# A change to a kernel

A Trainium2 kernel in Tile for eight cores. Each change is traced through the code before it is run; then its result is given, and at the end why.

## The inputs

From the reference program:

~~~python
D_MODEL = 1024
BATCH = 1
SEQ = 2048
DEPTH = 1
PLE_DIM = 256
RWKV_HEADS = 8
RWKV_HEAD_DIM = 64
RWKV_WIDTH = RWKV_HEADS * RWKV_HEAD_DIM
DECAY_LORA = 64
AAA_LORA = 64
MV_LORA = 32
GATE_LORA = 128
LNX_EPS = 64e-5
SWA_Q_HEADS = 8
SWA_KV_HEADS = 2
SWA_HEAD_DIM = 64
SWA_GROUP = SWA_Q_HEADS // SWA_KV_HEADS
SWA_WIDTH = SWA_Q_HEADS * SWA_HEAD_DIM
SWA_KV_WIDTH = SWA_KV_HEADS * SWA_HEAD_DIM
WINDOW = 128
BLOCK = 128
ATTN_SCALE = 1.0 / math.sqrt(SWA_HEAD_DIM)
REL_BUCKETS = 32
REL_MAX_DIST = 128
MIX_WIDTH = RWKV_WIDTH + SWA_WIDTH
D_FF = 4 * D_MODEL
NORM_EPS = 1e-6
RWKV_COLS = 3 * RWKV_WIDTH + DECAY_LORA + AAA_LORA + GATE_LORA
SWA_COLS = SWA_WIDTH + 2 * SWA_KV_WIDTH
IN_COLS = RWKV_COLS + SWA_COLS
kernel_name = "hymba_rwkv7_swa_sink_hybrid"
_drawn_inputs = setup_float32
def setup_float32(seed: int = 0) -> dict:
    key = jax.random.key(0)
    ks = iter(jax.random.split(key, 40))
    f32 = jnp.float32
    def nrm(shape, scale):
        return jax.random.normal(next(ks), shape, f32) * scale
    def gain(shape):
        return 1.0 + nrm(shape, 0.05)
    L, Lm1 = DEPTH, DEPTH - 1
    return {
        "x": nrm((BATCH, SEQ, D_MODEL), 1.0),
        "p": nrm((DEPTH, BATCH, SEQ, PLE_DIM), 1.0),
        "norm_mix_g": gain((L, D_MODEL)),
        "w_in": nrm((L, D_MODEL, IN_COLS), D_MODEL ** -0.5),
        "mu_shift": jax.random.uniform(next(ks), (L, RWKV_COLS), f32),
        "w0": jax.random.uniform(next(ks), (L, RWKV_WIDTH), f32, -5.0, 0.0),
        "w_up": nrm((L, DECAY_LORA, RWKV_WIDTH), 0.1),
        "a0": nrm((L, RWKV_WIDTH), 0.1),
        "a_up": nrm((L, AAA_LORA, RWKV_WIDTH), 0.5 * AAA_LORA ** -0.5),
        "g_up": nrm((L, GATE_LORA, RWKV_WIDTH), GATE_LORA ** -0.5),
        "vres_down": nrm((Lm1, D_MODEL, MV_LORA), D_MODEL ** -0.5),
        "mu_vres": jax.random.uniform(next(ks), (Lm1, MV_LORA), f32),
        "v0": 1.0 + nrm((Lm1, RWKV_WIDTH), 0.1),
        "vres_up": nrm((Lm1, MV_LORA, RWKV_WIDTH), 0.5 * MV_LORA ** -0.5),
        "k_k": 0.85 + nrm((L, RWKV_WIDTH), 0.05),
        "k_a": 1.0 + nrm((L, RWKV_WIDTH), 0.05),
        "r_k": nrm((L, RWKV_HEADS, RWKV_HEAD_DIM), 0.1),
        "lnx_g": gain((L, RWKV_WIDTH)),
        "lnx_b": nrm((L, RWKV_WIDTH), 0.01),
        "sinks": nrm((L, SWA_Q_HEADS), 1.0),
        "rel_bias": nrm((REL_BUCKETS, SWA_Q_HEADS), 0.5),
        "w_out": nrm((L, MIX_WIDTH, D_MODEL), MIX_WIDTH ** -0.5),
        "norm_mlp_g": gain((L, D_MODEL)),
        "w_ff_up": nrm((L, D_MODEL, D_FF), D_MODEL ** -0.5),
        "w_ff_down": nrm((L, D_FF, D_MODEL), D_FF ** -0.5),
        "ple_proj": nrm((L, PLE_DIM, D_MODEL), PLE_DIM ** -0.5),
        "ple_norm_g": gain((L, D_MODEL)),
        "ple_gate": nrm((L, D_MODEL, D_MODEL), D_MODEL ** -0.5),
        "final_norm_g": gain((D_MODEL,)),
    }
def setup_float32(seed=0):
    import zlib
    import numpy as np
    out = dict(_drawn_inputs(seed))
    spreads = {}
    factors = {'w_up': 3.183,
     'a0': 3.799,
     'k_k': 14.715,
     'k_a': 2.73,
     'lnx_g': 3.455,
     'lnx_b': 30.276,
     'sinks': 8.0,
     'ple_norm_g': 3.36,
     'rel_bias': 3.228}
    for name, (base, spread) in spreads.items():
        noise = np.random.default_rng([zlib.crc32(name.encode()), seed]).standard_normal(out[name].shape)
        drawn = base * np.exp(spread * noise) if base else spread * noise
        out[name] = __import__('jax').numpy.asarray(drawn.astype(out[name].dtype))
    for name, factor in factors.items():
        out[name] = (out[name] * factor).astype(out[name].dtype)
    return out
def setup_inputs():
    return {k: jnp.asarray(v).astype(jnp.bfloat16) for k, v in setup_float32(0).items()}
~~~

## The kernel

This version passes the check below. Parts that the changes do not touch are left out, as marked.

~~~python
import math
from contextlib import ExitStack
import ml_dtypes
import numpy as np
import concourse.bass as bass
from concourse import mybir
F32 = mybir.dt.float32
BF = mybir.dt.bfloat16
ACT = mybir.ActivationFunctionType
OP = mybir.AluOpType
AX = mybir.AxisListType
GROUPS = [list(range(8))]
# ... lines 13 to 16 left out
def _constants():
# ... lines 18 to 20 left out
    ident = np.eye(128)
    center = ident - same64 / 64.0
# ... lines 23 to 39 left out
    flag = np.zeros((8, 2), np.float32)
    flag[1:, 0] = 1.0
    flag[0, 1] = NEG
    return big.astype(ml_dtypes.bfloat16), hot2.astype(ml_dtypes.bfloat16), flag
def kernel(tc, ins, outs):
# ... lines 45 to 50 left out
    pid = nc.sync.partition_id()
    V, S, G, PE = nc.vector, nc.scalar, nc.gpsimd, nc.tensor
# ... lines 53 to 60 left out
    ):
        pools = {}
        def bank(name="b", dt=F32, tag=None):
            tag, bufs = pools[tag or pools["tag"]]
            return pools["pool"].tile([128, 512] if dt == F32 else [128, 1024], dt, name=name, tag=tag, bufs=bufs)
# ... lines 66 to 68 left out
        rp = rwx.enter_context(tc.sbuf_pool(name="rw", bufs=1))
        pools["pool"] = rwx.enter_context(tc.psum_pool(name="ps1", bufs=1))
        pools.update(prep=("prep", 2), sol=("sol", 4), swa=("swa", 2))
        slx = ExitStack()
# ... lines 73 to 79 stand in the diff
        mmk, ndk, adk, aok, scanm, flip = cb[:, 384:512], cb[:, 512:640], cb[:, 640:768], cb[:, 768:896], cb[:, 896:1152], cb[:, 1152:1280]
        flag = kp.tile([128, 2], F32, name="flag")
        pr = kp.tile([58, 128], BF, name="pr")
# ... lines 83 to 85 left out
        for nm, n in rows:
# ... lines 87 to 94 left out
        wtiles = [wp.tile([128, 8, 512], BF, name=f"win{i}", tag="w8k") for i in range(5)]
        order = [1536, 0, 512, 1024, 256, 768, 1280, 2304, 1792, 2048]
        wcol = {}
        win_d = ins["w_in"][0].rearrange("(k p) c -> p k c", p=128)
        def load_win(gi):
            c = order[gi]
            t = wtiles[gi // 2][:, :, (gi % 2) * 256 : (gi % 2) * 256 + 256]
# ... lines 102 to 108 stand in the diff
        snk = rp.tile([128, 8], BF, name="snk")
        pin = rp.tile([128, 2, 256], BF, name="pin")
        gple = rp.tile([128, 1024], BF, name="gple")
        gfin = kp.tile([128, 1024], BF, name="gfin")
        wple = rp.tile([128, 2, 1024], BF, name="wple")
# ... lines 114 to 120 stand in the diff
        row(S, "w0")
        nc.sync.dma_start(out=flag[:], in_=flag_d[bass.ds(pid, 1), :].to_broadcast([128, 2]))
        row(G, "a0")
        row(G, "k_k")
        row(G, "k_a")
        row(G, "r_k")
        load_win(0)
        load_win(1)
        row(nc.sync, "lnx_g")
# ... lines 130 to 137 stand in the diff
            load_win(gi)
        nc.sync.dma_start(out=hot[:], in_=hot_d[:, :])
        nc.sync.dma_start(out=rb[0:32, :], in_=ins["rel_bias"][:, :])
        nc.sync.dma_start(out=snk[:], in_=ins["sinks"][0:1, :].to_broadcast([128, 8]))
        nc.sync.dma_start(out=pin[:], in_=ins["p"][0, 0][bass.ds(pid * 256, 256), :].rearrange("(t p) f -> p t f", p=128))
        nc.sync.dma_start(out=wple[:], in_=ins["ple_proj"][0].rearrange("(k p) f -> p k f", p=128))
        nc.sync.dma_start(out=gple[:], in_=ins["ple_norm_g"][0:1, :].to_broadcast([128, 1024]))
# ... lines 145 to 152 left out
        wg_d = ins["ple_gate"][0].rearrange("(k p) f -> p k f", p=128)
        wout = [stream(wp, "w8k", wout_d, False, i, 5) for i in range(2)]
        wup = [stream(wp, "w8k", wup_d, False, i, 5) for i in range(3)]
        prm = kp.tile([128, 58], F32, name="prm")
        pb = bank("prb", BF, tag="sol")
        PE.transpose(pb[:, 0:58], pr[:], ident[0:58, 0:58])
# ... lines 159 to 167 stand in the diff
        o1 = off["mu_shift"]
        V.tensor_scalar(out=prx[:, 0:14], in0=prm[:, o1 : o1 + 14], scalar1=-1.0, scalar2=1.0, op0=OP.mult, op1=OP.add)
        o1 = off["w0"]
        V.tensor_scalar(out=prx[:, 14:22], in0=prm[:, o1 : o1 + 8], scalar1=0.5, scalar2=None, op0=OP.mult)
        o1 = off["k_a"]
        V.tensor_scalar(out=prx[:, 22:26], in0=prm[:, o1 : o1 + 4], scalar1=0.5, scalar2=None, op0=OP.mult)
        V.tensor_scalar(out=prx[:, 26:30], in0=prm[:, o1 : o1 + 4], scalar1=-0.5, scalar2=1.0, op0=OP.mult, op1=OP.add)
        rkm = rp.tile([128, 4, 128], BF, name="rkm")
        for j in range(4):
            V.tensor_scalar(out=rkm[:, j], in0=ones, scalar1=par("r_k", j), scalar2=None, op0=OP.mult)
# ... lines 178 to 192 stand in the diff
            for t in (1, 2, 0):
                V.tensor_scalar(out=dg[:, t], in0=ident, scalar1=rs[:, t : t + 1], scalar2=None, op0=OP.mult)
            hT = rp.tile([128, 8, 384], BF, name="hT")
            for k in range(8):
                b = bank("hTb", tag=("sol", "swa")[k % 2])
# ... lines 198 to 211 left out
            xwa = rp.tile([128, 256], BF, name="xwa")
            xg = rp.tile([128, 256], BF, name="xg")
            proj(12, xwa[:])
            S.activation(out=xwa[0:64, :], in_=xwa[0:64, :], func=ACT.Tanh)
            proj(13, xg[:])
            S.activation(out=xg[:], in_=xg[:], func=ACT.Tanh, scale=0.5)
# ... lines 218 to 231 stand in the diff
            Z = rp.tile([128, 5, 4, 128], BF, name="Z")
            XK = rp.tile([128, 4, 4, 128], BF, name="XK")
            zero = rp.tile([128, 512], BF, name="zero")
            V.memset(zero[:], 0.0)
            V.memset(UV[:], 0.0)
            V.memset(Z[:, 0], 0.0)
            id4 = ident.unsqueeze(1).to_broadcast([128, 4, 128])
            idr = rp.tile([128, 4, 64], BF, name="idr")
# ... lines 240 to 253 left out
            def m4(out, lhsT, rhs, start=True, stop=True):
                for c in range(4):
                    PE.matmul(out[:, c * 128 : c * 128 + 128], lhsT=lhsT[:, c], rhs=rhs[:, c], start=start, stop=stop, skip_group_check=True)
            def v4(b):
                return b[:].rearrange("p (j t) -> p j t", j=4)
            cnt = [0]
            def evict(out, in_):
                cnt[0] += 1
                if cnt[0] % 2:
# ... lines 263 to 293 stand in the diff
                G.tensor_scalar(out=th[:], in0=th[:], scalar1=1.0, scalar2=-c2, op0=OP.add, op1=OP.mult)
                V.tensor_tensor_scan(out=L[:], data0=scanm, data1=th[:], initial=0.0, op0=OP.mult, op1=OP.add)
                S.activation(out=Pc[:], in_=L[:], func=ACT.Exp)
                S.activation(out=Pi[:], in_=L[:], func=ACT.Exp, scale=-1.0)
                S.activation(out=ch(Pp[:])[:, :, 1:64], in_=ch(L[:])[:, :, 0:63], func=ACT.Exp)
                S.activation(out=Pend[:, j], in_=ch(L[:])[:, :, 63], func=ACT.Exp)
                S.activation(out=sq[:], in_=kT[:], func=ACT.Square, scale=par("k_k", j))
                bs = bank("ss_b")
                for tb in range(2):
                    PE.matmul(bs[:, tb * 2 : tb * 2 + 2], lhsT=sq[:, tb * 128 : tb * 128 + 128], rhs=ones[:, 0:128:64], start=True, stop=True, skip_group_check=True)
                rf = sp.tile([128, 4], F32, name="rnf", bufs=2)
# ... lines 305 to 314 stand in the diff
                G.tensor_mul(out=AR[:, j, :, 0, :], in0=ch(kn[:]), in1=ch(Pp[:]))
                G.tensor_mul(out=AR[:, j, :, 1, :], in0=ch(rT[:]), in1=ch(Pc[:]))
                V.tensor_scalar(out=tmp2[:], in0=taT[:], scalar1=-0.5, scalar2=-0.5, op0=OP.mult, op1=OP.add)
                V.tensor_mul(out=tmp2[:], in0=tmp2[:], in1=Pi[:])
                for h in range(2):
# ... lines 320 to 367 stand in the diff
                    for h in range(2):
                        q = half[h]
# ... lines 370 to 400 stand in the diff
                PE.matmul(b[0:8, 0:384], lhsT=rb[:], rhs=hot[:, i * 384 : i * 384 + 384], start=True, stop=True)
                V.tensor_copy(out=wv8[:, i * 384 : i * 384 + 384], in_=b[0:8, 0:384])
            G.dma_start(out=wd[:, :], in_=wv8[:])
            biasN = rp.tile([128, 8, 256], BF, name="biasN")
            biasT = rp.tile([128, 2, 8, 128], BF, name="biasT")
# ... lines 406 to 416 stand in the diff
                ms.append(front(j))
            for nm, lt, rh, add in chain_steps:
                for j in range(4):
                    m = ms[j]
                    if nm == "X0":
# ... lines 422 to 427 stand in the diff
                back(j)
            qT = rp.tile([128, 4, 256], BF, name="qT")
            for j in range(4):
                b = bank("q_b", tag="swa")
                w = wcol[1792 + j * 128]
                for k in range(8):
                    PE.matmul(b[:, 0:256], lhsT=w[:, k], rhs=hT[:, k, 128:384], start=(k == 0), stop=(k == 7))
                S.mul(out=qT[:, j], in_=b[:, 0:256], mul=0.125)
            kTT = rp.tile([128, 2, 384], BF, name="kTT")
            wk, wv = wcol[2304], wcol[2432]
            b = bank("k_b", tag="swa")
# ... lines 439 to 449 stand in the diff
            for t in range(3):
                for k in range(8):
                    PE.matmul(b[:, t * 128 : t * 128 + 128], lhsT=hT[:, k, t * 128 : t * 128 + 128], rhs=wv[:, k], start=(k == 0), stop=(k == 7))
            S.copy(out=va[:, :, :, 0:64], in_=b[:, 0:384].rearrange("p (t g d) -> p t g d", t=3, g=2))
            nmx = rp.tile([128, 2, 2, 4], BF, name="nmx")
# ... lines 455 to 471 stand in the diff
            for tb in range(2):
                V.tensor_sub(out=esk[:, tb], in0=nmx[:, tb], in1=nsk[:])
            S.activation(out=esk[:], in_=esk[:], func=ACT.Exp)
            swT = kp.tile([128, 4, 256], BF, name="swT")
# ... lines 476 to 491 stand in the diff
                    for j in range(4):
                        for kb in range(2):
                            PE.matmul(b[:, j * 66 : j * 66 + 65], lhsT=PT[:, kb, h, j * 128 : j * 128 + 128], rhs=va[:, tb + kb, j // 2, 0:65], start=(kb == 0), stop=(kb == 1))
                    b3 = b[:, 0:264].rearrange("p (j t) -> p j t", j=4)
                    den = rp.tile([128, 4], F32, name="den", bufs=2)
                    V.tensor_add(out=den[:], in0=b3[:, :, 64], in1=esk[:, tb, h])
# ... lines 498 to 512 left out
            er = kp.tile([128, 2], F32, name="er")
            for tb in range(2):
                bs = []
                for n in range(2):
                    b = bank("e_b", tag="swa")
                    for k in range(2):
                        PE.matmul(b[:], lhsT=pT[:, k, tb * 128 : tb * 128 + 128], rhs=wple[:, k, n * 512 : n * 512 + 512], start=(k == 0), stop=(k == 1))
# ... lines 520 to 547 stand in the diff
            for h in range(2):
                q = slice(h * 64, h * 64 + 64)
                b = bank("mt_b", tag="sol")
                for j in range(4):
                    PE.matmul(b[q, j * 64 : j * 64 + 64], lhsT=Z[q, 4, j, 64:128], rhs=ident[q, q], start=True, stop=True)
                evict(snd[q, :, 64:128], b[q, 0:256].rearrange("p (j t) -> p j t", j=4))
            with tc.collective(replica_groups=GROUPS, shared_outs=[allz[:]], sems=1) as cc:
# ... lines 555 to 572 stand in the diff
                for h in range(2):
                    q = slice(h * 64, h * 64 + 64)
                    b = bank("sp_b", tag="sol")
                    PE.matmul(b[q, 0:256], lhsT=ident[q, q], rhs=allz[q, r, :, 0:64], start=True, stop=r == 0, skip_group_check=True)
# ... lines 577 to 585 left out
            V.tensor_copy(out=S0[:], in_=Sp[:, bass.ds(pv, 1)].squeeze(1))
            for h in range(2):
                q = slice(h * 64, h * 64 + 64)
                for tb in range(2):
                    for j in range(4):
# ... lines 591 to 609 stand in the diff
        dbg("yT", yT[:])
# ... lines 611 to 613 left out
        with tc.sbuf_pool(name="ff", bufs=1) as fp, tc.psum_pool(name="ps2", bufs=1) as pools["pool"]:
# ... lines 615 to 703 left out
~~~

## The check

Each version is built for the chip and then run in the instruction-level simulator with its race detector on. The run must end, and the outputs must be finite and agree with the reference within bounds. A version can fail by a data race, a semaphore race, a deadlock, NaN or inf, wrong values, a read of memory that it has not written, or a refusal by the build. The simulator fills memory that was never written with NaN and refuses most reads of bytes that still belong to an earlier tile. Tile gives a tile its slot at its first write; tiles of one tag take their slots in the order in which the code first writes them, while other ready work may be reordered; a deadlock over slots is found when the kernel is built. The race detector takes semaphore waits and drains, with what follows from them, as order. Queue order serves between TensorE's matmuls and transposes, except in the row-tile case below; on another engine it does not order a compute instruction's write after an earlier compute instruction's read, whatever the distance. It also counts as data races, when nothing orders them, two engines on one PSUM bank and 32-partition quadrant, reads included; two matmuls from different row tiles of one tiling mode into one bank and quadrant; and two Pool instructions in which different Q7 cores both read or both write the same 16 partitions, the cores being counted from each operand's start partition. A wait on an engine's compute instruction covers its earlier compute instructions. Most reads of SBUF or PSUM bytes last written under another tensor's name are refused, padding included.

## Change 1, to the kernel above

~~~diff
--- before.py
+++ after.py
@@ -73,7 +73,10 @@
         sp = slx.enter_context(tc.sbuf_pool(name="solve", bufs=1))
         use("prep")
         xin = kp.tile([128, 2, 1024], BF, name="xin")
-        xh = sp.tile([128, 1024], BF, name="xh")
+        W = rp.tile([128, 2, 4, 4, 128], BF, name="W")
+        BK = rp.tile([128, 4, 4, 2, 64], BF, name="BK")
+        AR = rp.tile([128, 4, 4, 2, 64], BF, name="AR")
+        xh = W[:, 0, 0:2].rearrange("p a c t -> p (a c t)")
         xd = ins["x"][0]
         cb = kp.tile([128, 1280], BF, name="cb")
         ident, center, ones = cb[:, 0:128], cb[:, 128:256], cb[:, 256:384]
@@ -102,7 +105,8 @@
             nc.sync.dma_start(out=t, in_=win_d[:, :, c : c + 256])
             for half in range(2):
                 wcol[c + 128 * half] = t[:, :, half * 128 : half * 128 + 128]
-        lw = rp.tile([128, 512], BF, name="lw")
+        lw = rp.tile([128, 2, 512], BF, name="lw")
+        V.memset(lw[:], 0.0)
         gup = rp.tile([128, 512], BF, name="gup")
         hot = rp.tile([33, 768], BF, name="hot")
         rb = rp.tile([33, 8], BF, name="rb")
@@ -114,7 +118,7 @@
         V.memset(rb[:], NEG)
         for t in range(2):
             nc.sync.dma_start(out=xin[:, t], in_=xd[bass.ds(pid * 256 + t * 128, 128), :])
-        nc.sync.dma_start(out=xh[:], in_=xd[bass.ds((pid * 256 + 1920) % 2048, 128), :])
+        nc.sync.dma_start(out=xh, in_=xd[bass.ds((pid * 256 + 1920) % 2048, 128), :])
         S.dma_start(out=cb[:], in_=big_d[:, :])
         row(S, "norm_mix_g")
         row(S, "mu_shift")
@@ -130,8 +134,8 @@
         row(nc.sync, "lnx_b")
         row(nc.sync, "norm_mlp_g")
         load_win(2)
-        nc.sync.dma_start(out=lw[0:64, :], in_=ins["w_up"][0])
-        nc.sync.dma_start(out=lw[64:128, :], in_=ins["a_up"][0])
+        nc.sync.dma_start(out=lw[0:64, 0], in_=ins["w_up"][0])
+        nc.sync.dma_start(out=lw[64:128, 1], in_=ins["a_up"][0])
         nc.sync.dma_start(out=gup[:], in_=ins["g_up"][0])
         load_win(3)
         for gi in range(4, 10):
@@ -159,9 +163,22 @@
         V.tensor_copy(out=prm[:], in_=pb[:, 0:58])
         nhalf = kp.tile([128, 8], F32, name="nhalf")
         V.memset(nhalf[:], -0.5)
-        def rstd(out, in_, eps):
-            G.tensor_scalar(out=out, in0=in_, scalar1=eps, scalar2=None, op0=OP.add)
-            G.tensor_tensor(out=out, in0=out, in1=nhalf[:, 0 : out.shape[1]], op=OP.pow)
+        nw = kp.tile([128, 3, 16], F32, name="nw")
+        I32 = mybir.dt.int32
+        def rstd(out, in_, eps, scale=1.0):
+            n = out.free_size() if hasattr(out, "free_size") else int(np.prod(out.shape[1:]))
+            x, y, t = (nw[:, i, 0:n] for i in range(3))
+            V.tensor_scalar(out=x, in0=in_, scalar1=eps, scalar2=None, op0=OP.add)
+            V.tensor_scalar(out=y.bitcast(I32), in0=x.bitcast(I32), scalar1=1, scalar2=None, op0=OP.logical_shift_right)
+            V.tensor_scalar(out=y.bitcast(I32), in0=y.bitcast(I32), scalar1=-1.0, scalar2=float(0x5F3759DF), op0=OP.mult, op1=OP.add)
+            for it in range(3):
+                V.scalar_tensor_tensor(out=t, in0=y, scalar=-0.5, in1=y, op0=OP.mult, op1=OP.mult)
+                V.tensor_mul(out=t, in0=t, in1=x)
+                if it == 2 and scale != 1.0:
+                    V.tensor_scalar(out=t, in0=t, scalar1=1.5, scalar2=scale, op0=OP.add, op1=OP.mult)
+                    V.tensor_mul(out=out, in0=t, in1=y)
+                else:
+                    V.scalar_tensor_tensor(out=out if it == 2 else y, in0=t, scalar=1.5, in1=y, op0=OP.add, op1=OP.mult)
         def par(nm, i):
             return prm[:, off[nm] + i : off[nm] + i + 1]
         prx = kp.tile([128, 40], F32, name="prx")
@@ -178,15 +195,15 @@
         if True:
             ss = kp.tile([128, 3], F32, name="ss")
             rs = kp.tile([128, 3], F32, name="rs")
-            junk = sp.tile([128, 1024], BF, name="junk")
+            junk = BK[:, 0:2].rearrange("p a c b t -> p (a c b t)")
             dg = sp.tile([128, 3, 128], BF, name="dg")
-            xs = [xh[:], xin[:, 0], xin[:, 1]]
+            xs = [xh, xin[:, 0], xin[:, 1]]
             for t in (1, 2, 0):
                 if t == 2:
-                    jv = sp.tile([128, 1024], BF, name="jv")
-                    V.scalar_tensor_tensor(out=jv[:], in0=xs[t], scalar=1.0 / 1024.0, in1=xs[t], op0=OP.mult, op1=OP.mult, accum_out=ss[:, t : t + 1])
+                    jv = AR[:, 0:2].rearrange("p a c b t -> p (a c b t)")
+                    V.scalar_tensor_tensor(out=jv, in0=xs[t], scalar=1.0 / 1024.0, in1=xs[t], op0=OP.mult, op1=OP.mult, accum_out=ss[:, t : t + 1])
                 else:
-                    S.activation(out=junk[:], in_=xs[t], func=ACT.Square, scale=1.0 / 32.0, accum_out=ss[:, t : t + 1])
+                    S.activation(out=junk, in_=xs[t], func=ACT.Square, scale=1.0 / 32.0, accum_out=ss[:, t : t + 1])
             rstd(rs[:, 1:3], ss[:, 1:3], 1e-6)
             rstd(rs[:, 0:1], ss[:, 0:1], 1e-6)
             V.tensor_mul(out=rs[:, 0:1], in0=rs[:, 0:1], in1=flag[:, 0:1])
@@ -218,14 +235,11 @@
             V.tensor_scalar(out=xg[:], in0=xg[:], scalar1=0.5, scalar2=0.5, op0=OP.mult, op1=OP.add)
             vT = rp.tile([128, 4, 256], BF, name="vT")
             Pend = rp.tile([128, 4, 4], F32, name="Pend")
-            BK = rp.tile([128, 4, 4, 2, 64], BF, name="BK")
-            AR = rp.tile([128, 4, 4, 2, 64], BF, name="AR")
             E = rp.tile([128, 4, 256], BF, name="E")
             Fb = rp.tile([128, 4, 256], BF, name="Fb")
             GT = rp.tile([128, 4, 4, 64], BF, name="GT")
             BKT = rp.tile([128, 4, 4, 128], BF, name="BKT")
             UV = rp.tile([128, 2, 4, 4, 64], BF, name="UV")
-            W = rp.tile([128, 2, 4, 4, 128], BF, name="W")
             Rf = rp.tile([128, 4, 4, 64], BF, name="Rf")
             idp = rp.tile([128, 4, 4, 64], BF, name="idp")
             Rg = rp.tile([128, 4, 256], BF, name="Rg")
@@ -263,31 +277,52 @@
                     V.tensor_copy(out=out, in_=in_)
                 else:
                     S.copy(out=out, in_=in_)
-            tags = dict(AD="t1", N4="t1", D4="t1", D1="t2", A4="t2", ET="t2", N2="t3", D3="t3", X0="t3", A2="t4", A8="t4", X1="t4", D2="t5", X2="t5", AO="t6", X3="t6")
+            tags = dict(AD="t1", A4="t1", X0="t1", N2="t3", ET="t3", A2="t4", X1="t4", AO="t6", X2="t6", X3="t5")
+            D4t = [sp.tile([128, 4, 128], BF, name=f"D4{c}") for c in range(4)]
+            for c in range(4):
+                G.memset(D4t[c][:], 0.0)
             def sol(name):
                 return sp.tile([128, 4, 128], BF, name=name, tag=tags[name], bufs=4)
             def step(name, lhsT, rhs, add=None, out=None):
                 b = bank(name + "_b", tag="sol")
+                m4(b, lhsT, rhs)
+                t = sol(name)[:] if out is None else out
                 if add is not None:
-                    PE.matmul(b[:], lhsT=ident, rhs=add[:].rearrange("p j t -> p (j t)"), start=True, stop=False, skip_group_check=True)
-                m4(b, lhsT, rhs, start=add is None, stop=True)
-                t = sol(name)[:] if out is None else out
-                evict(t, v4(b))
+                    V.tensor_add(out=t, in0=v4(b), in1=add)
+                else:
+                    S.copy(out=t, in_=v4(b))
+                return t
+            def cstep(name, lhsT, rhs, add=None, block=None):
+                b = bank(name + "_b", tag="sol")
+                for c in range(4):
+                    PE.matmul(b[:, c * 64 : c * 64 + 64], lhsT=lhsT[:, c], rhs=rhs[:, c], start=True, stop=True, skip_group_check=True)
+                b4 = b[:, 0:256].rearrange("p (j t) -> p j t", j=4)
+                if block is not None:
+                    for h in range(2):
+                        q = half[h]
+                        V.tensor_add(out=block[q, :, q], in0=b4[q], in1=add[q])
+                    return block[:]
+                t = sp.tile([128, 4, 64], BF, name=name, tag="c" + name, bufs=4)[:]
+                if add is not None:
+                    V.tensor_add(out=t, in0=b4, in1=add)
+                else:
+                    S.copy(out=t, in_=b4)
                 return t
             half = [slice(0, 64), slice(64, 128)]
             def prep(j):
                 def tt(name, dt=BF):
                     return sp.tile([128, 256], dt, name=name, bufs=2)
-                rT, kT, taT, Pc, Pi, sq, kn, k2, tmp, tmp2 = (tt(n) for n in ("rT", "kT", "taT", "Pc", "Pi", "sq", "kn", "k2", "tmp", "tmp2"))
+                rT, kT, taT, Pc, Pi, kn, k2, tmp, tmp2 = (tt(n) for n in ("rT", "kT", "taT", "Pc", "Pi", "kn", "k2", "tmp", "tmp2"))
+                sq, rk, bv = k2, tmp, tmp2
                 th, L = tt("th", F32), tt("L", F32)
                 Pp = PPt[j % 2]
                 proj(j, rT[:])
                 proj(4 + j, kT[:])
                 proj(8 + j, vT[:, j])
                 bw = bank("lw_b")
-                PE.matmul(bw[:, 0:256], lhsT=lw[0:64, j * 128 : j * 128 + 128], rhs=xwa[0:64, :], start=True, stop=True)
+                PE.matmul(bw[:, 0:256], lhsT=lw[:, 0, j * 128 : j * 128 + 128], rhs=xwa[:], start=True, stop=True)
                 ba = bank("la_b")
-                PE.matmul(ba[:, 0:256], lhsT=lw[64:128, j * 128 : j * 128 + 128], rhs=xwa[64:128, :], start=True, stop=True)
+                PE.matmul(ba[:, 0:256], lhsT=lw[:, 1, j * 128 : j * 128 + 128], rhs=xwa[:], start=True, stop=True)
                 S.activation(out=th[:], in_=bw[:, 0:256], func=ACT.Tanh, scale=0.5, bias=prx[:, 14 + j : 15 + j])
                 S.activation(out=taT[:], in_=ba[:, 0:256], func=ACT.Tanh, scale=0.5, bias=prx[:, 18 + j : 19 + j])
                 c2 = 0.5 * math.exp(-0.5)
@@ -305,10 +340,11 @@
                 rnb = sp.tile([128, 4], BF, name="rnb", bufs=2)
                 V.tensor_scalar(out=rf[:], in0=bs[:, 0:4], scalar1=1e-24, scalar2=None, op0=OP.max)
                 G.tensor_tensor(out=rnb[:], in0=rf[:], in1=nhalf[:, 0:4], op=OP.pow)
+                rn2 = sp.tile([128, 4, 64], BF, name="rn2", bufs=2)
+                G.tensor_copy(out=rn2[:], in_=rnb[:].unsqueeze(2).to_broadcast([128, 4, 64]))
                 bn = bank("rn_b")
                 for tb in range(2):
-                    for h in range(2):
-                        PE.matmul(bn[half[h], tb * 128 : tb * 128 + 128], lhsT=rnb[:, tb * 2 + h : tb * 2 + h + 1].to_broadcast([128, 64]), rhs=ident, start=True, stop=True, skip_group_check=True)
+                    PE.matmul(bn[:, tb * 128 : tb * 128 + 128], lhsT=rn2[:, tb * 2 : tb * 2 + 2].rearrange("p a t -> p (a t)"), rhs=ident, start=True, stop=True, skip_group_check=True)
                 V.scalar_tensor_tensor(out=kn[:], in0=kT[:], scalar=par("k_k", j), in1=bn[:, 0:256], op0=OP.mult, op1=OP.mult)
                 V.tensor_scalar(out=tmp[:], in0=taT[:], scalar1=prx[:, 22 + j : 23 + j], scalar2=prx[:, 26 + j : 27 + j], op0=OP.mult, op1=OP.add)
                 V.tensor_mul(out=k2[:], in0=kT[:], in1=tmp[:])
@@ -320,48 +356,51 @@
                     q = half[h]
                     V.tensor_mul(out=BK[q, j, :, h, :], in0=ch(kn[q]), in1=ch(tmp2[q]))
                     V.tensor_mul(out=BK[q, j, :, 1 - h, :], in0=ch(k2[q]), in1=ch(Pi[q]))
-                rk = tt("rk")
                 G.tensor_mul(out=rk[:], in0=rT[:], in1=k2[:])
                 bb = bank("bo_b")
                 PE.matmul(bb[:, 0:256], lhsT=rkm[:, j], rhs=rk[:], start=True, stop=True)
                 bg = bank("g_b")
                 PE.matmul(bg[:, 0:256], lhsT=gup[:, j * 128 : j * 128 + 128], rhs=xg[:], start=True, stop=True)
-                bv = tt("bv")
                 V.tensor_mul(out=bv[:], in0=bb[:, 0:256], in1=vT[:, j])
                 S.mul(out=E[:, j], in_=bg[:, 0:256], mul=par("lnx_g", j))
                 V.scalar_tensor_tensor(out=Fb[:, j], in0=bv[:], scalar=par("lnx_b", j), in1=bg[:, 0:256], op0=OP.add, op1=OP.mult)
             def front(j):
                 ND, AB = NDt[j], ABt[j]
-                for h in range(2):
-                    q = half[h]
-                    b = bank("mm_b", tag="sol")
-                    for c in range(4):
-                        PE.matmul(b[:, c * 128 : c * 128 + 128], lhsT=BK[q, j, c].rearrange("p a t -> p (a t)"), rhs=AR[q, j, c].rearrange("p a t -> p (a t)"), start=True, stop=True)
-                    V.tensor_mul(out=W[:, h, j], in0=v4(b), in1=mmk.unsqueeze(1).to_broadcast([128, 4, 128]))
-                    G.tensor_mul(out=ND[q, :, q], in0=W[q, h, j, :, 0:64], in1=ndk[q, q].unsqueeze(1).to_broadcast([64, 4, 64]))
-                    b = bank("a_b", tag="sol")
-                    for c in range(4):
-                        PE.matmul(b[q, c * 64 : c * 64 + 64], lhsT=AR[q, j, c, 0, :], rhs=BK[q, j, c, h, :], start=True, stop=True)
-                    S.copy(out=AB[q, :, q], in_=b[q, 0:256].rearrange("p (j t) -> p j t", j=4))
+                bm = [bank("mm_b", tag="sol") for h in range(2)]
+                for c in range(4):
+                    for h in range(2):
+                        q = half[h]
+                        PE.matmul(bm[h][:, c * 128 : c * 128 + 128], lhsT=BK[q, j, c].rearrange("p a t -> p (a t)"), rhs=AR[q, j, c].rearrange("p a t -> p (a t)"), start=True, stop=True)
                 bkp = sp.tile([128, 4, 128], BF, name="bkp", bufs=2)
                 G.tensor_mul(out=bkp[:], in0=BK[:, j].rearrange("p c a t -> p c (a t)"), in1=Pend[:, j].unsqueeze(2).to_broadcast([128, 4, 128]))
                 G.tensor_mul(out=idp[:, j], in0=idr[:], in1=Pend[:, j].unsqueeze(2).to_broadcast([128, 4, 64]))
+                ba = [bank("a_b", tag="sol") for h in range(2)]
+                for c in range(4):
+                    for h in range(2):
+                        q = half[h]
+                        PE.matmul(ba[h][q, c * 64 : c * 64 + 64], lhsT=AR[q, j, c, 0, :], rhs=BK[q, j, c, h, :], start=True, stop=True)
+                D1 = sp.tile([128, 4, 64], BF, name="D1", bufs=4)
+                for h in range(2):
+                    q = half[h]
+                    V.tensor_mul(out=W[:, h, j], in0=v4(bm[h]), in1=mmk.unsqueeze(1).to_broadcast([128, 4, 128]))
+                    G.tensor_mul(out=ND[q, :, q], in0=W[q, h, j, :, 0:64], in1=ndk[q, q].unsqueeze(1).to_broadcast([64, 4, 64]))
+                    G.tensor_add(out=D1[q], in0=ND[q, :, q], in1=idr[q])
+                    S.copy(out=AB[q, :, q], in_=ba[h][q, 0:256].rearrange("p (j t) -> p j t", j=4))
+                bv = bank("v_b", tag="sol")
+                for c in range(4):
+                    for h in range(2):
+                        PE.matmul(bv[half[1 - h], c * 64 : c * 64 + 64], lhsT=vT[:, j, c * 64 : c * 64 + 64], rhs=center[:, half[h]], start=True, stop=True, skip_group_check=True)
+                for h in range(2):
+                    q = half[1 - h]
+                    S.copy(out=UV[q, h, j], in_=bv[q, 0:256].rearrange("p (j t) -> p j t", j=4))
                 bt = bank("bkt_b", BF, tag="sol")
                 for c in range(4):
                     PE.transpose(bt[:, c * 128 : c * 128 + 128], bkp[:, c], ident)
                 S.copy(out=BKT[:, j], in_=bt[:, 0:512].rearrange("p (j t) -> p j t", j=4))
-                bv = bank("v_b", tag="sol")
-                for c in range(4):
-                    for h in range(2):
-                        PE.matmul(bv[half[1 - h], c * 64 : c * 64 + 64], lhsT=vT[:, j, c * 64 : c * 64 + 64], rhs=center[:, half[h]], start=True, stop=True, skip_group_check=True)
-                for h in range(2):
-                    q = half[1 - h]
-                    S.copy(out=UV[q, h, j], in_=bv[q, 0:256].rearrange("p (j t) -> p j t", j=4))
-                AD, AO, D1 = sol("AD")[:], sol("AO")[:], sol("D1")[:]
+                AD, AO = sol("AD")[:], sol("AO")[:]
                 V.tensor_mul(out=AD, in0=AB[:], in1=adk.unsqueeze(1).to_broadcast([128, 4, 128]))
                 V.tensor_mul(out=AO, in0=AB[:], in1=aok.unsqueeze(1).to_broadcast([128, 4, 128]))
-                G.tensor_add(out=D1, in0=ND[:], in1=id4)
-                return dict(ND=ND[:], AD=AD, AO=AO, D1=D1)
+                return dict(ND=ND[:], AD=AD, AO=AO, D1=D1[:])
             def x0(j, m):
                 bx = bank("x0_b", tag="sol")
                 for c in range(4):
@@ -370,31 +409,37 @@
                         PE.matmul(bx[q, c * 128 : c * 128 + 64], lhsT=AR[:, j, c, 0, :], rhs=ident[:, q], start=True, stop=True, skip_group_check=True)
                         PE.matmul(bx[q, c * 128 + 64 : c * 128 + 128], lhsT=W[:, h, j, c, 0:64], rhs=UV[:, h, j, c, :], start=True, stop=True, skip_group_check=True)
                 m["X0"] = sol("X0")[:]
-                evict(m["X0"], v4(bx))
+                S.copy(out=m["X0"], in_=v4(bx))
             chain_steps = [
-                ("N2", "AD", "ND", None), ("A2", "ND", "AD", None), ("D2", "A2", "D1", "D1"), ("N4", "A2", "N2", None),
-                ("A4", "N2", "A2", None), ("D3", "A4", "D2", "D2"), ("A8", "N4", "A4", None), ("D4", "A8", "D3", "D3"),
-                ("ET", "AO", "D4", None), ("X0", None, None, None), ("X1", "D4", "X0", None), ("X2", "ET", "X1", "X1"),
+                ("N2", "AD", "ND", None), ("A2", "ND", "AD", None), ("A4", "N2", "A2", None), ("D2", "A2", "D1", "D1"),
+                ("D3", "A4", "D2", "D2"), ("Yd", "A4", "D3", None), ("X0", None, None, None), ("D4", "A4", "Yd", "D3"),
+                ("ET", "AO", "D4", None), ("X1", "D4", "X0", None), ("X2", "ET", "X1", "X1"),
                 ("X3", "ET", "X2", "X1"), ("X4", "ET", "X3", "X1"),
             ]
             def back(j):
                 for h in range(2):
                     q = half[h]
                     G.tensor_copy(out=UV[q, h, j], in_=XK[q, j, :, 64:128])
+                bg = [bank("gt_b", tag="sol") for h in range(2)]
+                br = [bank("rf_b", tag="prep") for h in range(2)]
                 for h in range(2):
                     q = half[h]
-                    bg = bank("gt_b", tag="sol")
-                    PE.matmul(bg[q, 0:256], lhsT=ident[q, q], rhs=idp[q, j].rearrange("p j t -> p (j t)"), start=True, stop=False, skip_group_check=True)
-                    for c in range(4):
-                        PE.matmul(bg[q, c * 64 : c * 64 + 64], lhsT=XK[q, j, c, 0:64], rhs=BKT[q, j, c, q], start=False, stop=True, skip_group_check=True)
-                    evict(GT[q, j], bg[q, 0:256].rearrange("p (j t) -> p j t", j=4))
+                    PE.matmul(bg[h][q, 0:256], lhsT=ident[q, q], rhs=idp[q, j].rearrange("p j t -> p (j t)"), start=True, stop=False, skip_group_check=True)
+                for c in range(4):
+                    for h in range(2):
+                        q = half[h]
+                        PE.matmul(bg[h][q, c * 64 : c * 64 + 64], lhsT=XK[q, j, c, 0:64], rhs=BKT[q, j, c, q], start=False, stop=True, skip_group_check=True)
                 for h in range(2):
                     q = half[h]
-                    br = bank("rf_b", tag="prep")
-                    PE.matmul(br[q, 0:256], lhsT=ident[q, q], rhs=AR[q, j, :, 1, :], start=True, stop=False, skip_group_check=True)
-                    for c in range(4):
-                        PE.matmul(br[q, c * 64 : c * 64 + 64], lhsT=XK[q, j, c, 0:64], rhs=W[q, h, j, c, 64:128], start=False, stop=True, skip_group_check=True)
-                    evict(Rf[q, j], br[q, 0:256].rearrange("p (j t) -> p j t", j=4))
+                    PE.matmul(br[h][q, 0:256], lhsT=ident[q, q], rhs=AR[q, j, :, 1, :], start=True, stop=False, skip_group_check=True)
+                for c in range(4):
+                    for h in range(2):
+                        q = half[h]
+                        PE.matmul(br[h][q, c * 64 : c * 64 + 64], lhsT=XK[q, j, c, 0:64], rhs=W[q, h, j, c, 64:128], start=False, stop=True, skip_group_check=True)
+                for h in range(2):
+                    q = half[h]
+                    evict(GT[q, j], bg[h][q, 0:256].rearrange("p (j t) -> p j t", j=4))
+                    evict(Rf[q, j], br[h][q, 0:256].rearrange("p (j t) -> p j t", j=4))
             wv8 = rp.tile([8, 768], BF, name="wv8")
             for i in range(2):
                 b = bank("rel_b", tag="swa")
@@ -406,11 +451,8 @@
             G.dma_start(out=biasN[:], in_=bass.AP(wd, 384, [[1, 128], [768, 8], [1, 256]]))
             for kb in range(2):
                 G.dma_start(out=biasT[:, kb], in_=bass.AP(wd, 129 - 128 * kb, [[1, 128], [768, 8], [1, 128]]))
-            frow = rp.tile([1, 256], BF, name="frow")
-            V.memset(frow[:], 0.0)
-            V.tensor_copy(out=frow[:, 0:128], in_=flag[0:1, 1:2].to_broadcast([1, 128]))
-            onerow = rp.tile([1, 128], BF, name="onerow")
-            V.memset(onerow[:], 1.0)
+            biasP = rp.tile([128, 8, 128], BF, name="biasP")
+            V.tensor_scalar(out=biasP[:], in0=biasN[:, :, 0:128], scalar1=flag[:, 1:2], scalar2=None, op0=OP.add)
             ms = []
             for j in range(4):
                 prep(j)
@@ -422,6 +464,8 @@
                         x0(j, m)
                     elif nm == "X4":
                         step(nm, m[lt], m[rh], add=m[add], out=XK[:, j])
+                    elif nm in ("D2", "D3", "Yd", "D4"):
+                        m[nm] = cstep(nm, m[lt], m[rh], add=m[add] if add else None, block=D4t[j] if nm == "D4" else None)
                     else:
                         m[nm] = step(nm, m[lt], m[rh], add=m[add] if add else None)
             for j in range(4):
@@ -439,11 +483,8 @@
             for k in range(8):
                 PE.matmul(b[:, 0:384], lhsT=wk[:, k], rhs=hT[:, k], start=(k == 0), stop=(k == 7))
             S.copy(out=kTT[:, 0], in_=b[:, 0:384])
-            b = bank("k_b", tag="swa")
             for h in range(2):
-                for k in range(8):
-                    PE.matmul(b[h * 64 : h * 64 + 64, 0:384], lhsT=wk[:, k, (1 - h) * 64 : (1 - h) * 64 + 64], rhs=hT[:, k], start=(k == 0), stop=(k == 7))
-            S.copy(out=kTT[:, 1], in_=b[:, 0:384])
+                G.dma_start(out=kTT[half[h], 1], in_=kTT[half[1 - h], 0])
             va = rp.tile([128, 3, 2, 66], BF, name="va")
             V.memset(va[:], 1.0)
             b = bank("v_b2", tag="swa")
@@ -455,17 +496,23 @@
             nsk = rp.tile([128, 2, 4], BF, name="nsk")
             V.tensor_scalar(out=nsk[:], in0=snk[:].rearrange("p (j h) -> p h j", h=2), scalar1=-1.0, scalar2=None, op0=OP.mult)
             for tb in range(2):
-                for h in range(2):
-                    q = slice(h * 64, h * 64 + 64)
-                    for jj in range(2):
-                        b = bank("lg_b", tag="swa")
-                        PE.matmul(b[:], lhsT=flip, rhs=biasN[:, h + 4 * jj : h + 4 * jj + 3 : 2, :], start=True, stop=False, skip_group_check=True)
+                for jj in range(2):
+                    bs = [bank("lg_b", tag="swa") for h in range(2)]
+                    for h in range(2):
+                        hs = slice(h + 4 * jj, h + 4 * jj + 3, 2)
+                        b3 = bs[h][:].rearrange("p (j t) -> p j t", j=2)
                         if tb == 0:
-                            PE.matmul(b[:], lhsT=onerow[:], rhs=frow[:].unsqueeze(1).to_broadcast([1, 2, 256]), start=False, stop=False, skip_group_check=True)
-                        for i in range(2):
+                            PE.matmul(b3[:, :, 0:128], lhsT=flip, rhs=biasP[:, hs, :], start=True, stop=False, skip_group_check=True)
+                            PE.matmul(b3[:, :, 128:256], lhsT=flip, rhs=biasN[:, hs, 128:256], start=False, stop=False, skip_group_check=True)
+                        else:
+                            PE.matmul(bs[h][:], lhsT=flip, rhs=biasN[:, hs, :], start=True, stop=False, skip_group_check=True)
+                    for i in range(2):
+                        for h in range(2):
+                            q = half[h]
                             j = jj * 2 + i
-                            PE.matmul(b[:, i * 256 : i * 256 + 256], lhsT=qT[q, j, tb * 128 : tb * 128 + 128], rhs=kTT[q, (j // 2) ^ h, tb * 128 : tb * 128 + 256], start=False, stop=True, skip_group_check=True)
-                        V.tensor_reduce(out=nmx[:, tb, h, jj * 2 : jj * 2 + 2], in_=b[:].rearrange("p (j t) -> p j t", j=2), axis=AX.X, op=OP.max, negate=True)
+                            PE.matmul(bs[h][:, i * 256 : i * 256 + 256], lhsT=qT[q, j, tb * 128 : tb * 128 + 128], rhs=kTT[q, (j // 2) ^ h, tb * 128 : tb * 128 + 256], start=False, stop=True, skip_group_check=True)
+                    for h in range(2):
+                        V.tensor_reduce(out=nmx[:, tb, h, jj * 2 : jj * 2 + 2], in_=bs[h][:].rearrange("p (j t) -> p j t", j=2), axis=AX.X, op=OP.max, negate=True)
             for tb in range(2):
                 V.tensor_tensor(out=nmx[:, tb], in0=nmx[:, tb], in1=nsk[:], op=OP.min)
             esk = rp.tile([128, 2, 2, 4], F32, name="esk")
@@ -476,16 +523,18 @@
             for tb in range(2):
                 PT = rp.tile([128, 2, 2, 512], BF, name="PT", bufs=1)
                 for kb in range(2):
-                    for h in range(2):
-                        q = slice(h * 64, h * 64 + 64)
-                        b = bank("lt_b", tag="swa")
-                        PE.matmul(b[:], lhsT=flip, rhs=biasT[:, kb, h:8:2, :], start=True, stop=False, skip_group_check=True)
+                    bs = [bank("lt_b", tag="swa") for h in range(2)]
+                    t0 = (tb + kb) * 128
+                    for h in range(2):
+                        PE.matmul(bs[h][:], lhsT=flip, rhs=biasT[:, kb, h:8:2, :], start=True, stop=False, skip_group_check=True)
                         for j in range(4):
-                            t0 = (tb + kb) * 128
-                            PE.matmul(b[:, j * 128 : j * 128 + 128], lhsT=kTT[q, (j // 2) ^ h, t0 : t0 + 128], rhs=qT[q, j, tb * 128 : tb * 128 + 128], start=False, stop=False, skip_group_check=True)
-                        for j in range(4):
-                            PE.matmul(b[:, j * 128 : j * 128 + 128], lhsT=nmx[:, tb, h, j : j + 1].to_broadcast([128, 128]), rhs=ident, start=False, stop=True, skip_group_check=True)
-                        S.activation(out=PT[:, kb, h], in_=b[:], func=ACT.Exp, bias=flag[:, 1:2] if (tb == 0 and kb == 0) else 0.0)
+                            PE.matmul(bs[h][:, j * 128 : j * 128 + 128], lhsT=nmx[:, tb, h, j : j + 1].to_broadcast([128, 128]), rhs=ident, start=False, stop=False, skip_group_check=True)
+                    for j in range(4):
+                        for h in range(2):
+                            q = half[h]
+                            PE.matmul(bs[h][:, j * 128 : j * 128 + 128], lhsT=kTT[q, (j // 2) ^ h, t0 : t0 + 128], rhs=qT[q, j, tb * 128 : tb * 128 + 128], start=False, stop=True, skip_group_check=True)
+                    for h in range(2):
+                        S.activation(out=PT[:, kb, h], in_=bs[h][:], func=ACT.Exp, bias=flag[:, 1:2] if (tb == 0 and kb == 0) else 0.0)
                 so = rp.tile([128, 4, 2, 64], BF, name="so", bufs=1)
                 for h in range(2):
                     b = bank("pv_b", tag="swa")
@@ -520,28 +569,33 @@
                     S.activation(out=jple[:], in_=b[:], func=ACT.Square, scale=1.0 / 32.0, accum_out=es[:, tb, n : n + 1])
                     bs.append(b)
                 V.tensor_add(out=er[:, tb : tb + 1], in0=es[:, tb, 0:1], in1=es[:, tb, 1:2])
-                rstd(er[:, tb : tb + 1], er[:, tb : tb + 1], 1e-6)
-                V.tensor_scalar(out=er[:, tb : tb + 1], in0=er[:, tb : tb + 1], scalar1=0.5, scalar2=None, op0=OP.mult)
+                rstd(er[:, tb : tb + 1], er[:, tb : tb + 1], 1e-6, scale=0.5)
                 for n in range(2):
                     V.scalar_tensor_tensor(out=ep[:, tb, n * 512 : n * 512 + 512], in0=bs[n][:], scalar=er[:, tb : tb + 1], in1=gple[:, n * 512 : n * 512 + 512], op0=OP.mult, op1=OP.mult)
             slx.close()
             xp = rwx.enter_context(tc.sbuf_pool(name="xch", bufs=1))
-            Y = [bank("yE", tag="prep"), bank("yO", tag="prep")]
-            for h in range(2):
-                PE.matmul(Y[h][:], lhsT=zero[:, 0:128], rhs=zero[:], start=True, stop=False, skip_group_check=True)
+            LZ = xp.tile([128, 4, 4, 64], BF, name="LZ")
+            for c2 in range(2):
+                b = bank("lz_b", tag="sol")
+                for i in range(2):
+                    for j in range(4):
+                        for h in range(2):
+                            q = half[h]
+                            col = i * 256 + j * 64
+                            PE.matmul(b[q, col : col + 64], lhsT=BKT[:, j, c2 * 2 + i, q], rhs=UV[:, h, j, c2 * 2 + i, :], start=True, stop=True, skip_group_check=True)
+                evict(LZ[:, c2 * 2 : c2 * 2 + 2], b[:].rearrange("p (c j t) -> p c j t", c=2, j=4))
             for c in range(4):
-                t0 = (c % 2) * 64
+                bz = [bank("z_b", tag="sol") for h in range(2)]
+                for j in range(4):
+                    for h in range(2):
+                        q = half[h]
+                        PE.matmul(bz[h][q, j * 128 : j * 128 + 128], lhsT=GT[q, j, c, :], rhs=Z[q, c, j, :], start=(j == 0), stop=False, skip_group_check=True)
                 for h in range(2):
                     q = half[h]
-                    bz = bank("z_b", tag="sol")
-                    for j in range(4):
-                        PE.matmul(bz[q, j * 128 : j * 128 + 128], lhsT=GT[q, j, c, :], rhs=Z[q, c, j, :], start=(j == 0), stop=False, skip_group_check=True)
-                    for j in range(4):
-                        PE.matmul(bz[q, j * 128 : j * 128 + 64], lhsT=BKT[:, j, c, q], rhs=UV[:, h, j, c, :], start=False, stop=(j == 3), skip_group_check=True)
-                    if h:
-                        S.copy(out=Z[q, c + 1], in_=bz[q, :].rearrange("p (j t) -> p j t", j=4))
-                    else:
-                        V.tensor_copy(out=Z[q, c + 1], in_=bz[q, :].rearrange("p (j t) -> p j t", j=4))
+                    z4 = bz[h][q, :].rearrange("p (j t) -> p j t", j=4)
+                    PE.matmul(z4[:, :, 0:64], lhsT=ident[q, q], rhs=LZ[q, c], start=False, stop=True, skip_group_check=True)
+                S.copy(out=Z[half[1], c + 1], in_=bz[1][half[1], :].rearrange("p (j t) -> p j t", j=4))
+                V.tensor_copy(out=Z[half[0], c + 1], in_=bz[0][half[0], :].rearrange("p (j t) -> p j t", j=4))
             snd = xp.tile([128, 4, 128], BF, name="snd")
             allz = xp.tile([128, 8, 4, 128], BF, name="allz")
             V.tensor_copy(out=snd[:, :, 0:64], in_=Z[:, 4, :, 0:64])
@@ -555,18 +609,31 @@
                 (recv,) = cc.sems
                 inc = cc.remote_dma_broadcast_einops(allz[:].rearrange("p r j t -> p r (j t)"), snd[:].rearrange("p j t -> p (j t)"), remote_sem=recv, repeat="R p f -> S p R f")
                 cc.wait_inc(recv, inc, acquire=[allz[:]])
+            Y = [bank("yE", tag="prep"), bank("yO", tag="prep")]
+            for h in range(2):
+                PE.matmul(Y[h][:], lhsT=zero[:, 0:128], rhs=zero[:], start=True, stop=False, skip_group_check=True)
             for c in range(4):
                 t0 = (c % 2) * 64
                 for h in range(2):
-                    q = half[h]
-                    bq = bank("rg_b", tag="sol")
                     for j in range(4):
                         col = (c // 2) * 256 + j * 64
                         PE.matmul(Y[h][t0 : t0 + 64, col : col + 64], lhsT=W[:, h, j, c, 64:128], rhs=UV[:, h, j, c, :], start=False, stop=False, skip_group_check=True)
-                        if c:
-                            PE.matmul(Y[h][t0 : t0 + 64, col : col + 64], lhsT=Rf[q, j, c, :], rhs=Z[q, c, j, 0:64], start=False, stop=False, skip_group_check=True)
-                        PE.matmul(bq[q, j * 64 : j * 64 + 64], lhsT=Z[q, c, j, 64:128], rhs=Rf[q, j, c, :], start=True, stop=True)
-                    evict(Rg[q, :, c * 64 : c * 64 + 64], bq[q, 0:256].rearrange("p (j t) -> p j t", j=4))
+            for c in range(1, 4):
+                t0 = (c % 2) * 64
+                for j in range(4):
+                    for h in range(2):
+                        q = half[h]
+                        col = (c // 2) * 256 + j * 64
+                        PE.matmul(Y[h][t0 : t0 + 64, col : col + 64], lhsT=Rf[q, j, c, :], rhs=Z[q, c, j, 0:64], start=False, stop=False, skip_group_check=True)
+            for c in range(4):
+                bq = [bank("rg_b", tag="sol") for h in range(2)]
+                for j in range(4):
+                    for h in range(2):
+                        q = half[h]
+                        PE.matmul(bq[h][q, j * 64 : j * 64 + 64], lhsT=Z[q, c, j, 64:128], rhs=Rf[q, j, c, :], start=True, stop=True)
+                for h in range(2):
+                    q = half[h]
+                    evict(Rg[q, :, c * 64 : c * 64 + 64], bq[h][q, 0:256].rearrange("p (j t) -> p j t", j=4))
             Sp = xp.tile([128, 8, 4, 64], BF, name="Sp")
             V.memset(Sp[:, 0], 0.0)
             for r in range(7):
@@ -591,19 +658,21 @@
                         col = tb * 256 + j * 64
                         PE.matmul(Y[h][:, col : col + 64], lhsT=Rg[q, j, tb * 128 : tb * 128 + 128], rhs=S0[q, j, :], start=False, stop=True, skip_group_check=True)
             yT = kp.tile([128, 4, 256], BF, name="yT")
+            sqy = xp.tile([128, 2, 8, 64], F32, name="sqy")
+            vs = xp.tile([128, 2, 2, 4], F32, name="vs")
+            for h in range(2):
+                S.activation(out=sqy[:, h], in_=Y[h][:].rearrange("p (j t) -> p j t", j=8), func=ACT.Square, scale=0.125)
+                V.tensor_reduce(out=vs[:, h].rearrange("p a j -> p (a j)"), in_=sqy[:, h], axis=AX.X, op=OP.add)
+            vsf = vs[:].rearrange("p h a j -> p (h a j)")
+            rstd(vsf, vsf, 64e-5)
+            yh = xp.tile([128, 2, 4, 2, 64], BF, name="yh")
             for tb in range(2):
-                yh = rp.tile([128, 4, 2, 64], BF, name="yh", bufs=1)
                 for h in range(2):
                     y3 = Y[h][:, tb * 256 : tb * 256 + 256].rearrange("p (j t) -> p j t", j=4)
-                    sqy = rp.tile([128, 4, 64], F32, name="sqy", bufs=1)
-                    S.activation(out=sqy[:], in_=y3, func=ACT.Square, scale=0.125)
-                    vs = rp.tile([128, 4], F32, name="vs", bufs=2)
-                    V.tensor_reduce(out=vs[:], in_=sqy[:], axis=AX.X, op=OP.add)
-                    rstd(vs[:], vs[:], 64e-5)
-                    V.tensor_mul(out=yh[:, :, h, :], in0=y3, in1=vs[:].unsqueeze(2).to_broadcast([128, 4, 64]))
+                    V.tensor_mul(out=yh[:, tb, :, h, :], in0=y3, in1=vs[:, h, tb].unsqueeze(2).to_broadcast([128, 4, 64]))
                 b = bank("yt_b", BF, tag="sol")
                 for j in range(4):
-                    PE.transpose(b[:, j * 128 : j * 128 + 128], yh[:, j].rearrange("p h d -> p (h d)"), ident)
+                    PE.transpose(b[:, j * 128 : j * 128 + 128], yh[:, tb, j].rearrange("p h d -> p (h d)"), ident)
                 tsl = slice(tb * 128, tb * 128 + 128)
                 V.tensor_mul(out=yT[:, :, tsl], in0=b[:, 0:512].rearrange("p (j t) -> p j t", j=4), in1=E[:, :, tsl])
                 V.tensor_add(out=yT[:, :, tsl], in0=yT[:, :, tsl], in1=Fb[:, :, tsl])
~~~

### Trace

1. The hunks, in diff order.
- `W`, `BK`, `AR` move earlier in `rp`; `xh` becomes a view of `W`.
- `lw` grows to [128, 2, 512], zeroed; the two DMAs fill half of each plane.
- `rstd` becomes a VectorE bit-trick and Newton loop over `nw` [128, 3, 16].
- `junk` and `jv` become views of `BK` and `AR`.
- The `tags` table is rewritten. `D4t`, `step` and `cstep` are new or changed.
- `prep`: `sq`, `rk`, `bv` alias other tiles; the lora matmuls take K=128; `rn2` is added.
- `front`, `chain_steps` and `back` are reordered; `D1` is compact.
- `biasP` replaces `frow` and `onerow`; a second `kTT` plane comes by DMA.
- Attention loops interleave heads; `LZ` is precomputed; `Y` comes after the collective; the y norm is batched.

2. Views. `W[:, 0, 0:2]` holds 2·4·128 = 1024 elements, and `BK[:, 0:2]` and `AR[:, 0:2]` hold 2·4·2·64 = 1024. Is `xh` written under its own name before use? The DMA `out=xh` writes W's bytes and the Square reads the same tile. The later `V.tensor_mul(out=W[:, h, j]...)` overwrites after the reads in code order, and Tile carries that dependency. Closed.

3. `lw`. `lw[0:64, 0]` gets w_up, and rows 64 to 127 of plane 0 stay zero from `V.memset(lw[:], 0.0)`. Multiplying all of `xwa` by plane 0 adds zero times finite values. Plane 1 mirrors this. Every row of `xwa` is written by `proj(12, xwa[:])`. Closed.

4. `rstd`. For n=2, x = in+eps; y is the bits shifted right by one; then -y + 0x5F3759DF through fp32. The Trainium skill says in its VectorE pages that integer operands go through fp32, exact only below 2^24. Does that ruin the seed? Near 5e8 to 1.6e9 the rounding step is at most 128 units in the bit pattern, about 1e-5 relative, and three Newton steps remove it. `t` = -0.5·y²·x, then (t+1.5)·y. With scale 0.5 the last pass yields (t+1.5)·0.5·y. The largest printed n is 16 (`vsf`: 2·2·4), which fits `nw`. Sound.

5. Algebra of the chain. Before: D4 = A8·D3 + D3. Now `Yd` uses A4 on D3, and D4 = A4·Yd + D3, which is A4 applied twice. Compact D1: head h on rows `half[h]`, 64 columns, and block-diagonal lhsT keeps heads apart. `block[q, :, q]` writes the diagonal blocks, and `G.memset(D4t[c][:], 0.0)` supplies the rest. The values agree.

6. Slots of `sp`, four per tag, by the new table.
- t3: N2 ×4, then ET ×4. N2's last reader is A4, before ET. Fine.
- t4: A2, then X1. A2's readers are A4 and D2, earlier. Fine.
- t6: AO, then X2. AO's reader is ET, earlier. Fine.
- t5: X3 alone.
- t1: AD ×4, A4 ×4, X0 ×4. AD's readers are N2 and A2, before A4. A4's readers are D3, Yd and D4.

Does X0 come after D4? The list reads `("Yd", "A4", "D3", None), ("X0", None, None, None), ("D4", "A4", "Yd", "D3")`. X0 precedes D4, so X0's first write must take a t1 slot while A4 still has a later reader.

7. Is that only a delay? PSUM tag "sol" has `sol=("sol", 4)`, four banks. Loop order is step outside, j inside.
- Yd j=0..3 uses four banks, and each is released by its `S.copy`.
- `x0` j=0: `bx = bank("x0_b", tag="sol")`, whose matmuls read AR, ident, W and UV, then `S.copy(out=m["X0"], in_=v4(bx))`. The copy is X0[0]'s first write.
- The four t1 slots hold A4[0..3]. A slot is free once all accessors of its A4 have finished, so X0[0]'s copy waits on some A4[j], hence on that j's D4 matmuls, which read `lhsT=A4`.
- x0_b for j=1, 2, 3 takes the other three banks, and their copies wait in the same way.
- `cstep("D4", ...)` j=0: `bank("D4_b", tag="sol")` is the fifth sol bank counted from x0_b[0]. Its first write is the D4 matmul, so it needs x0_b[0] released, which needs X0[0]'s copy.

8. Can any order escape? Tiles of one tag are first written in code order, so D4_b[0] cannot take a sol bank before x0_b[0..3]. Could X0 get another t1 slot? AD[0..3] filled the four, A4[0..3] replaced them, and nothing frees one: each A4[j] is read by D4 step j, and all those steps come after all X0 steps in sol order. Could D4_b use another tag? `cstep` names "sol". Could x0_b be released without the copy? The copy is its reader. Cycle: X0[0] copy → A4 released → D4 matmul → sol bank → X0[0] copy. It follows from counts alone, 4 slots and 4 banks, on every schedule.

9. Previously X0 was under t3 with N2 and D3, and all of D3's readers (D4) preceded X0 in the list, so the old order had no such loop.

10. Remaining places.
- `front`: two mm_b and two a_b fill four sol banks; their evictions go to W and AB, none waiting on a later sol bank. Heads in different row tiles use different banks.
- `back`: two banks of sol and two of prep; ident opens each with start, then accumulation. Fine.
- `kTT[half[h], 1]` comes by DMA from `kTT[half[1-h], 0]`; this equals the swapped-head projection.
- `biasP` covers keys 0 to 127 only, where `frow` was nonzero.
- Logits at tb=0: the second matmul, with start=False, writes columns 128 to 255, whose bits the first start cleared. The Trainium skill's PSUM page says such a matmul overwrites, so that holds.
- `LZ`: each (q, column) region is written once; adding it through `ident` keeps the sum.

11. Weighed: steps 2 to 5 and 10 close. The cycle of steps 7 and 8 needs no particular timing and arises when slots are assigned at build, ahead of any run. The forecast is a deadlock over the t1 and sol slots, between the X0 copies and the D4 matmuls.

Verdict before the run: it deadlocks (chance of passing: 4 in 100).

### Result

The version deadlocked.

~~~text
concourse.bass_interp.DeadlockException: Deadlock detected!
Tile wst_2219 (needed by I-2220, InstDMACopy from kernel.py::152) is waiting for a slot of tag 'w8k' of pool 'wA' (bufs=5); all of that tag's slots are held by wst_169, wst_171, wst_173, wst_175, wst_177.
Tile rf_b_1382 (needed by I-1394, InstMatmult from kernel.py::434) is waiting for a slot of tag 'prep' of pool 'ps1' (bufs=2); all of that tag's slots are held by rf_b_1352, rf_b_1353.
Tile X0_1125 (needed by I-1126, InstTensorCopy from kernel.py::412) is waiting for a slot of tag 't1' of pool 'solve' (bufs=4); all of that tag's slots are held by A4_1001, A4_1008, A4_1015, A4_1022.
Tile D4_b_1184 (needed by I-1185, InstMatmult from kernel.py::298) is waiting for a slot of tag 'sol' of pool 'ps1' (bufs=4); all of that tag's slots are held by x0_b_1108, x0_b_1127, x0_b_1146, x0_b_1165.
If the tiles on a line above must be live at the same time, raise bufs= for their tag or give some of them another tag.
Core 0, ins I-1145, InstTensorCopy from kernel.py::412 deadlocked waiting for instruction I-1126, InstTensorCopy from kernel.py::412 to start in instruction I-1145
Core 0, ins I-1164, InstTensorCopy from kernel.py::412 deadlocked waiting for instruction I-1145, InstTensorCopy from kernel.py::412 to start in instruction I-1164
Core 0, ins I-1186, InstMatmult from kernel.py::298 deadlocked waiting for instruction I-1185, InstMatmult from kernel.py::298 to start in instruction I-1186
Core 0, ins I-1187, InstMatmult from kernel.py::298 deadlocked waiting for instruction I-1186, InstMatmult from kernel.py::298 to start in instruction I-1187
Core 0, ins I-1189, InstTensorTensor from kernel.py::303 deadlocked waiting for instruction I-1188, InstMatmul
~~~

## Trying a fix

Steps 6 to 8 found this: X0_1125 waits for tag `t1`, held by A4_1001 to A4_1022; D4_b_1184 waits for `sol`, held by x0_b_1108 to x0_b_1165. X0 needs other slots; `t5` holds only X3, first written after X1's reads. The message's end is cut.

~~~diff
--- before.py
+++ after.py
@@ -278,5 +278,5 @@
                 else:
                     S.copy(out=out, in_=in_)
-            tags = dict(AD="t1", A4="t1", X0="t1", N2="t3", ET="t3", A2="t4", X1="t4", AO="t6", X2="t6", X3="t5")
+            tags = dict(AD="t1", A4="t1", N2="t3", ET="t3", A2="t4", X1="t4", AO="t6", X2="t6", X0="t5", X3="t5")
             D4t = [sp.tile([128, 4, 128], BF, name=f"D4{c}") for c in range(4)]
             for c in range(4):
~~~

The X0 copies find four empty `t5` slots, so the four `sol` banks come free and D4 can read A4. X3 then waits only for the X1 matmuls, which precede it. No tag, slot or byte is added, since X0 and X3 have one shape. The `rf_b` and `w8k` waits should follow from the same stop. The remaining risk is a race or wrong values elsewhere in a large change that never ran; passing is more likely than not. Chance of passing: 77 in 100.

The patched version passed the check.

The run confirms that with `X0="t5"` the kernel builds and passes the check; the patched version was not run on a chip. The patch cures the fault: no X0 copy needs an A4 slot any longer. It gives up nothing of the change: step order, compact blocks and `bufs=4` stay, and X3 already depends on X1 through X2. The printed `tags` table shows no other place to mend. No hunk was tested alone.

## Why change 1 failed

The deciding rule is Tile's: a tile takes its slot at its first write, and the tiles of one tag are first written in code order. A slot of a tag may therefore pass to a new tile only if the last reader of the old tile in that slot does not itself wait for the new one. Before the change `X0="t3"` followed N2 and D3, whose last readers, A4 and D4, both stood before X0 in `chain_steps`, and A4 lay in `t2`.

On a chip. The build stops while the instructions are being ordered, so no program exists and nothing reaches a chip.

The trace in hindsight. The forecast was right, and steps 6 to 8 decided it. Step 9 holds too: in the old table X0 shared t3 with N2 and D3, and D4, D3's reader, came before X0.

Step 3 rested on `proj`, whose body is left out. The first result settled the slot question only. The patched version keeps the code that steps 2 to 5 and 10 closed, and its pass bears out those closures under the simulator.

To carry over. When a change reorders a chain of steps and reassigns tags together, list for each tag the last reader of the old tiles and check that it precedes the first write of the new ones in code order; if it does not, check whether that reader waits for the new tile, by its data or through a slot of any tag that the waiting instructions hold, as here a PSUM bank.
